# A change to a kernel

A Trainium2 kernel in raw Bass. Each change is traced through the code before it is run; then its result is given, and at the end why.

## The inputs

From the reference program:

~~~python
D_MODEL = 1024
BATCH = 1
SEQ = 1024
DEPTH = 1
HEAD_DIM = 64
ATTN_HEADS = 8
ATTN_KV_HEADS = 2
ATTN_GROUP = ATTN_HEADS // ATTN_KV_HEADS
RET_HEADS = 8
ATTN_WIDTH = ATTN_HEADS * HEAD_DIM
KV_WIDTH = ATTN_KV_HEADS * HEAD_DIM
RET_WIDTH = RET_HEADS * HEAD_DIM
MIX_WIDTH = ATTN_WIDTH + RET_WIDTH
IN_PROJ = ATTN_WIDTH + 2 * KV_WIDTH + 4 * RET_WIDTH
WINDOW = 128
BLOCK = 128
RET_CHUNK = 128
ROPE_THETA = 10000.0
D_FF = -(-8 * D_MODEL // (3 * 256)) * 256
EPS = 1e-6
NEG_INF = -1e30
DIL_GROUPS = ((128, 1), (512, 4), (2048, 16))
N_GROUPS = 3
HEADS_PER_GROUP = 4
N_ATTN_HEADS = N_GROUPS * HEADS_PER_GROUP
ATTN_W = N_ATTN_HEADS * HEAD_DIM
ATTN_OUT_W = HEADS_PER_GROUP * HEAD_DIM
BLK = 128
SGU_CHUNK = 128
SGU_GROUPS = 4
SGU_W = 512
SGU_GROUP_W = SGU_W // SGU_GROUPS
N_BRANCH = 2
IN_W = 3 * ATTN_W + 2 * SGU_W + N_BRANCH * D_MODEL
MEM_LEN = 256
MEM_HEADS = 4
MEM_HEAD_DIM = 128
MEM_W = MEM_HEADS * MEM_HEAD_DIM
D_FF_2 = -(-8 * D_MODEL // (3 * 256)) * 256
def setup_inputs(seed=0):
    out = dict(first_inputs(seed))
    for name, value in second_inputs(seed + 1).items():
        if name != "x":
            out[name + "_2"] = value
    return out
def setup_inputs(seed=0):
    import zlib
    import numpy as np
    out = dict(_drawn_inputs(seed))
    spreads = {}
    factors = {'q_norm_w': 8.0,
     'k_norm_w': 8.0,
     'attn_sink': 8.0,
     'ret_norm_w': 6.138,
     'ffn_norm_w': 3.774,
     'g_mix_2': 6.577,
     'b_gate_2': 4.126,
     'g_sgu_2': 8.0,
     'g_cross_2': 8.0,
     'g_mem_2': 8.0,
     'g_ffn_2': 13.162}
    for name, (base, spread) in spreads.items():
        noise = np.random.default_rng([zlib.crc32(name.encode()), seed]).standard_normal(out[name].shape)
        drawn = base * np.exp(spread * noise) if base else spread * noise
        out[name] = __import__('jax').numpy.asarray(drawn.astype(out[name].dtype))
    for name, factor in factors.items():
        out[name] = (out[name] * factor).astype(out[name].dtype)
    return out
~~~

## The kernel

This version passes the check below. Parts that the changes do not touch are left out, as marked.

~~~python
from contextlib import ExitStack
import numpy as np
import concourse.bass as bass
from concourse import mybir
F32 = mybir.dt.float32
F32R = mybir.dt.float32r
ACT = mybir.ActivationFunctionType
ALU = mybir.AluOpType
AX = mybir.AxisListType
P = 128
S = 1024
D = 1024
KT = D // P
HALF = 512
NB = S // P
FF = 2816
FT = FF // P
# ... lines 18 to 40 left out
FAST = FT - 2
DOWNS = FT // 2
# ... lines 43 to 49 left out
    for kind, b in SEQ:
# ... lines 51 to 73 left out
DONE, SLOT, FREED, PIECE, N_DONE = ffn_tables()
N_SLOT, N_PIECE = len(FREED), len(PIECE)
SLOT_OF = {n: key for key, n in SLOT.items()}
PIECE_OF = {n: key for key, n in PIECE.items()}
def down_tile(i, o):
    return (2 * (o % 8 // 2) + o % 2, o // 8) if i == DOWNS - 1 else (o // 2, o % 2)
V_N1, V_F1, V_GMIX, V_GCROSS, V_GMEM, V_GFFN, V_GFIN = (8 * i for i in range(7))
V_BGATE = 56
V_QN, V_KN = 72, 73
# ... lines 83 to 130 left out
    def __init__(self, sem, n=0):
        self.sem, self.n, self.reg, self.per = sem, n, None, 0
# ... lines 133 to 155 left out
def program(nc, xT, memT, ws, vec, cst, rope, bias, wsp, bsg, outT):
    ctx = ExitStack()
    uses = stage_bank_uses()
    def sem(name):
        return ctx.enter_context(nc.semaphore(name))
    with ctx:
# ... lines 162 to 178 left out
        ACC = sb(ctx, "ACC", [P, 2, HALF])
        SQ = sb(ctx, "SQ", [P, 2, HALF])
        XX = sb(ctx, "XX", [P, 2048])
# ... lines 182 to 202 left out
        with ExitStack() as st:
            H = sb(st, "H", [P, KT, S])
# ... lines 205 to 237 left out
        with ExitStack() as st:
            sb(st, "gap3", [P, KT, S])
            CQ = sb(st, "CQ", [P, 4, S])
            MT = sb(st, "MT", [P, KT, MEM])
            MH = sb(st, "MH", [P, KT, MEM], F32R)
            ML = sb(st, "ML", [P, KT, MEM], F32R)
# ... lines 244 to 246 left out
        PS = ctx.enter_context(nc.psum_tensor("PS", [P, 8, HALF], F32))
        SB, OB, MB = 4, 6, 7
        IDENT, BD, ONES = (CST[:, c:c + P] for c in (C_ID, C_BD, C_ONE))
        def v(col, n=1):
            return VEC[:, col:col + n]
        def half(h):
            return slice(h * HALF, (h + 1) * HALF)
        def blk(b, n=1):
            return slice(b * P, (b + n) * P)
# ... lines 256 to 262 stand in the diff
        full = [sem(f"bank{b}_full") for b in range(6)]
        free = [sem(f"bank{b}_free") for b in range(6)]
        scaled, x_high, x_split = map(sem, ("scaled", "x_high", "x_split"))
        squared, summed = map(sem, ("squared", "summed"))
        col_sum, root, inv_root, spread = map(sem, ("col_sum", "root", "inv_root", "spread"))
        m_full, m_free = map(sem, ("m_full", "m_free"))
        sq_ready, proj_done, rot_read = map(sem, ("sq_ready", "proj_done", "rot_read"))
        scores, masked, negmax, exped, probs = map(sem, ("scores", "masked", "negmax", "exped", "probs"))
        turned, pt_ready, pv_done, o_out = map(sem, ("turned", "pt_ready", "pv_done", "o_out"))
        act_step, dve_step = map(sem, ("act_step", "dve_step"))
        vec_ready = sem("vec_ready")
        r_tab_d, r_tab_a = map(sem, ("r_tab_d", "r_tab_a"))
        r_turned, r_kz, r_kv, r_state, r_qx, r_in, r_si, r_out, r_copied = map(sem, (
            "r_turned", "r_kz", "r_kv", "r_state", "r_qx", "r_in", "r_si", "r_out", "r_copied"))
        r_sq, r_sum, r_root, r_inv, r_spread, r_norm = map(sem, ("r_sq", "r_sum", "r_root", "r_inv", "r_spread", "r_norm"))
        gate_th, gated, turned_heads, rst_made = map(sem, ("gate_th", "gated", "turned_heads", "rst_made"))
        head_inv, key_done, query_root, r_dec = map(sem, ("head_inv", "key_done", "query_root", "r_dec"))
        prod, w_sum, w_high, w_high0, w_low = map(sem, ("prod", "w_sum", "w_high", "w_high0", "w_low"))
        t_made, t_high, t_split = map(sem, ("t_made", "t_high", "t_split"))
        raw_ring = [sem(f"raw_ring{q}") for q in range(6)]
        p1_copied, u2_made, c11_made, v_made, c22_made, w_made, c21_made, c12_made = map(sem, (
            "p1_copied", "u2_made", "c11_made", "v_made", "c22_made", "w_made", "c21_made", "c12_made"))
        th_made, gate_mul, hid_made, hid_high, hid_low, h_added = map(sem, (
            "th_made", "gate_mul", "hid_made", "hid_high", "hid_low", "h_added"))
        diffs, rescaled = map(sem, ("diffs", "rescaled"))
        gelu_sq, gelu_arg, gelu_th, v_root, v_ready, w_masked = map(sem, (
            "gelu_sq", "gelu_arg", "gelu_th", "v_root", "v_ready", "w_masked"))
        ya_val, ya_high, ya_split, ys_val, ys_high, ys_split, mix_read, merged = map(sem, (
            "ya_val", "ya_high", "ya_split", "ys_val", "ys_high", "ys_split", "mix_read", "merged"))
# ... lines 292 to 298 stand in the diff
            return ([(u0, 0), (u0 + 1, 0), (u0, 1), (u0 + 1, 1)]
                    + [(u, h) for u in range(u0 + 2, u1) for h in range(2)])
        SLOTS1 = slots(0, U_WO1)
# ... lines 302 to 305 left out
        def prob(s):
            return XX[:, 768 * (s % 2):768 * (s % 2) + 768].rearrange("p (a b) -> p a b", a=2)
        XI = XX[:, 0:1024].rearrange("p (d j b) -> p d j b", d=2, j=4)
        CST2 = XX[:, 1024:1024 + NCONST - C_DIF1]
# ... lines 310 to 384 left out
        def by_residue(dst, h, g):
            d = (1, 4, 16)[g]
            return dst.rearrange("p (r j) -> p j r", r=d)[:, h * (HALF // d):(h + 1) * (HALF // d), :]
# ... lines 388 to 391 left out
        def p3(c):
            place = (XX[:, 0:512], XX[:, 512:1024], SQ[:, 0])[c % 3]
            return place.rearrange("p (a b) -> p a b", a=2)
        def pt3(c):
            return XX[:, 1024 + 512 * (c % 2):1536 + 512 * (c % 2)].rearrange("p (a b) -> p a b", a=2)
        RAW4 = WRAW[:].rearrange("p j (q c) -> p (j q) c", q=2)
        WHS = WH[:].rearrange("p j (q c) -> p (j q) c", q=2)
# ... lines 399 to 404 stand in the diff
            return raw(PIECE[kind, b, q])
        def raw_loaded(eng, f, kind, b, q):
            r = PIECE[kind, b, q]
# ... lines 408 to 432 left out
        def _(sp):
            for j in range(2):
                sp.dma_start(WRAW[:, j], ws[WS_AT[j]]).then_inc(raw_in[j], 16)
            for u in range(2, U_RK):
                sp.wait_ge(unit_split, 2 * u - 2)
                sp.dma_start(WRAW[:, u % 2], ws[WS_AT[u]]).then_inc(raw_in[u % 2], 16)
            with sp.Fori(U_RK // 2, U_FFN1 // 2) as i:
                for j in range(2):
                    sp.wait_ge(unit_split, 4 * i + 2 * j - 2)
                    sp.dma_start(WRAW[:, j], ws[2 * i + j]).then_inc(raw_in[j], 16)
            def raw_freed(f, r):
                kind, b, q = PIECE_OF[r]
                if kind == "fast" and q == "A11":
                    sp.wait_ge(w_sum, 4 * (FAST * f + b - 2) + SUM_AT["S4"])
                else:
                    name = {"A21": "P7", "A22": "P4", "A12": "P3"}[q] if kind == "fast" else q
                    sp.wait_ge(w_low, N_SLOT * f + SLOT[kind, b, name] + 1)
            def ffn(f, u0):
                for r in range(N_PIECE):
                    kind, b, q = PIECE_OF[r]
                    if r < 4:
                        sp.wait_ge(unit_split, 2 * (u0 - 1 + r // 2))
                    if r >= 6:
                        raw_freed(f, r - 6)
                    if kind == "down":
                        n = 2 * b // 8
                        u = FFN_AT[f] + sum(2 * m + KT for m in PARTS[:n]) + 2 * PARTS[n] + 2 * q
                        c = (2 * b - 8 * n) * P
                        sp.dma_start(raw(r).rearrange("p (u c) -> p u c", u=2),
                                     ws[u:u + 2, :, c:c + 2 * P].rearrange("u p c -> p u c")).then_inc(raw_ring[r % 6], 16)
                    else:
                        n = b // 8
                        u = FFN_AT[f] + sum(2 * m + KT for m in PARTS[:n]) + 2 * (b - 8 * n) + (q in ("A21", "A22"))
                        c = HALF * (q in ("A12", "A22"))
                        sp.dma_start(raw(r), ws[u][:, c:c + HALF]).then_inc(raw_ring[r % 6], 16)
            ffn(0, U_FFN1)
            for j in range(2):
                for q in range(2):
                    raw_freed(0, N_PIECE - 6 + 2 * j + q)
                sp.dma_start(WRAW[:, j], ws[U_FFN1 + j + N_FFN]).then_inc(raw_in[j], 16)
            with sp.Fori(U_FFN1 // 2 + 1, U_FFN2 // 2) as i:
                for j in range(2):
# ... lines 475 to 480 stand in the diff
                pool.wait_ge(raw_in[j], 16 * i + 16)
                if wait_used:
                    pool.wait_ge(full[2 * j + 1], i)
                for q in range(2):
                    c = slice(512 * q, 512 * q + 512)
# ... lines 486 to 516 left out
            def plain(f, b, u0):
                for q in QUARTERS:
# ... lines 519 to 521 left out
                    else:
                        pool.wait_ge(prod, N_DONE * f + FREED[s - 4])
# ... lines 524 to 528 left out
            def fast(f, b):
                at = FAST * f + b - 2
                a11, a21, a22, a12 = (raw_of("fast", b, q) for q in QUARTERS)
                base = N_SLOT * f + SLOT["fast", b, "P1"]
# ... lines 533 to 536 left out
                pool.tensor_tensor(S1, a21, a22, ALU.add).then_inc(w_sum, 1)
# ... lines 538 to 540 left out
                for n, name in enumerate(GROUPS):
# ... lines 542 to 544 left out
                    if name == "P1":
                        pool.wait_ge(w_low, base + 1)
                        pool.wait_ge(w_sum, 4 * at + SUM_AT["S3"])
                        pool.tensor_tensor(a11, S1, a11, ALU.subtract).then_inc(w_sum, 1)
                    if name == "P2":
                        raw_loaded(pool, f, "fast", b, "A12")
                        pool.wait_ge(w_low, base + 3)
                        pool.wait_ge(w_sum, 4 * at + SUM_AT["S2"])
                        pool.tensor_tensor(a12, a12, a11, ALU.subtract).then_inc(w_sum, 1)
            def ffn(f, u0):
                for kind, b in SEQ:
                    if kind == "plain":
                        plain(f, b, u0)
                    elif kind == "fast":
                        fast(f, b)
                    else:
                        for q in range(4):
                            s = SLOT["down", b, q]
# ... lines 563 to 572 stand in the diff
                pool.wait_ge(raw_in[j], 16 * i + 16)
                for q in range(2):
                    c = slice(512 * q, 512 * q + 512)
                    pool.wait_ge(prod, FREED[N_SLOT - 4 + 2 * j + q])
                    pool.tensor_tensor(WH[:, j, c], WRAW[:, j, c], ONES[:, 0:1].to_broadcast((P, 512)), ALU.mult).then_inc(hi_split, 1)
                    pool.wait_ge(hi_split, 4 * i + 2 * j + q + 1)
                    pool.tensor_tensor(WL[:, j, c], WRAW[:, j, c], WH[:, j, c].bitcast(F32), ALU.subtract).then_inc(unit_split, 1)
            with pool.Fori(i + 1, U_FFN2 // 2) as i:
# ... lines 581 to 586 stand in the diff
            def products(bank, j, kts, rh, rl, wcol=0, cols=HALF, hook=None, split=None):
                for n, kt in enumerate(kts):
                    if split is not None and n in (0, 4):
                        pe.wait_ge(unit_split, split - 1 + n // 4)
                    if hook is not None:
                        hook(kt)
                    w = slice(wcol + n * P, wcol + (n + 1) * P)
# ... lines 594 to 596 left out
                    last = pe.matmul(out, WL[:, j, w], rh(kt), start=False, stop=(n == len(kts) - 1))
                last.then_inc(full[bank], 1)
            def unit_half(u, h, hook=None):
# ... lines 600 to 602 left out
                products(bank, j, range(KT), lambda kt: XH[:, kt, half(h)], lambda kt: XL[:, kt, half(h)], hook=hook,
                         split=None if h else 2 * u + 2)
            def first_units(u0, xs, k=None, between=None):
                for h in range(2):
                    for u in (u0, u0 + 1):
                        bank = 2 * (u % 2) + h
# ... lines 609 to 619 stand in the diff
                            j = u % 2
                            bank = 2 * j + h
                            w = blk(kt)
# ... lines 623 to 628 left out
                            last = pe.matmul(PS[:, bank], WH[:, j, w], XL[:, kt, half(h)], start=False, stop=(kt == KT - 1))
                            if kt == KT - 1:
                                last.then_inc(full[bank], 1)
            def norm_sums(k, h):
                pe.wait_ge(summed, 2 * h + 2 if not k else 16 * k + 4 if h else 16 * k - 4 if k in (2, 5) else 16 * k + 3)
                for b in range(4 * h, 4 * h + 4):
                    last = pe.matmul(PS[:, MB, b:b + 1], ACC[:, b // 4, blk(b % 4)], ONES[:, 0:1], start=True, stop=True)
                last.then_inc(col_sum, 1)
            def norm_spread(k, h):
                pe.wait_ge(inv_root, 2 * k + h + 1)
                for b in range(4 * h, 4 * h + 4):
                    last = pe.matmul(PS[:, OB + h, blk(b % 4)], STAT[:, 8 + b:9 + b].to_broadcast((P, P)), IDENT,
                                     start=True, stop=True)
                last.then_inc(spread, 1)
# ... lines 643 to 864 left out
            def ffn(f, u0, xs, k):
# ... lines 866 to 871 left out
                def plain(b):
                    first = 4 * b
                    if b == 0:
                        for bank in range(4):
                            pe.wait_ge(free[bank], uses[u0][bank])
                    else:
                        pe.wait_ge(x_split, xs + 16)
                        pe.wait_ge(free[4], uses[u0][4])
                        pe.wait_ge(free[5], uses[u0][5])
                    for h in range(2):
                        for kt in range(KT):
# ... lines 883 to 885 left out
                            for m in range(2):
# ... lines 887 to 898 left out
                                if kt == KT - 1 or (h, kt, m) == (1, 3, 1):
                                    last.then_inc(prod, 1)
                def fast(b):
                    at = FAST * f + b - 2
                    pe.wait_ge(hid_made, 44 * f + 2 * (b - 2) + 2)
                    for name in GROUPS:
                        bank = 4 * (b % 2) + GROUP_BANK[name]
                        if b % 2 and name in ("P1", "P6", "P2", "P7"):
                            pe.wait_ge(h_added, 16 * DOWNS * f + 16 * ((b - 3) // 2) + 13 + GROUP_BANK[name])
# ... lines 908 to 920 left out
                        last.then_inc(prod, 1)
                def down(i):
                    ends = i == DOWNS - 1
                    pe.wait_ge(hid_low, 44 * f + 4 * i + (3 if ends else 4))
                    for o in range(16):
                        t, h = down_tile(i, o)
                        bank = o % 4 if ends else 4 + o % 4
                        s = SLOT["down", i, t // 2]
                        if o >= 4:
                            pe.wait_ge(h_added, 16 * DOWNS * f + 16 * i + o - 3)
                        if ends and o == 8:
                            pe.wait_ge(hid_low, 44 * f + 4 * i + 4)
                        pe.wait_ge(w_low, split + s + 1)
# ... lines 934 to 941 stand in the diff
                    elif kind == "fast":
# ... lines 943 to 951 stand in the diff
                g, b, j = place(s)
                _, K, _ = QKV[g % 2]
                Q = QKV[g % 2][0]
# ... lines 955 to 1125 left out
            def scores3(c):
                j, b = c // 8, c % 8
                if c < 2:
                    for k in range(4):
                        pe.wait_ge(free[k], uses[U_CO][k])
                    pe.wait_ge(vm_copied, 4)
# ... lines 1132 to 1184 left out
            norm_spread(4, 0)
            norm_sums(4, 1)
            ffn(1, U_FFN2, XS_F2, 4)
            norm_spread(5, 1)
        @block.scalar
        def _(act):
            nsq = Count(squared)
            nm = Count(m_full)
            nx = Count(x_high)
            nsc = Count(scaled)
# ... lines 1195 to 1201 stand in the diff
                               bias=v(V_EPS)).then_inc(root, 1)
            def high(dst, src, scale=1.0):
                act.activation(dst, src, ACT.Copy, scale=scale).then_inc(x_high, 1)
# ... lines 1205 to 1211 stand in the diff
                    high(XH[:, n % 8, half(n // 8)], XX[:, (n % 2) * HALF:(n % 2 + 1) * HALF])
            def square(t, h, bank, use):
                act.wait_ge(free[bank], use + 1)
                act.wait_ge(summed, nsq.n - 1)
                act.activation(SQ[:, nsq.n % 2], H[:, t, half(h)], ACT.Square).then_inc(squared, 1)
# ... lines 1217 to 1226 left out
            for q in range(4):
                act.dma_start(x_piece(H, q), x_piece(xT, q)).then_inc(x_part[q], 16)
# ... lines 1229 to 1234 left out
            def x_square(q):
                if q >= 2:
                    act.wait_ge(summed, q - 1)
                act.activation(x_squares(q), x_piece(H, q), ACT.Square).then_inc(squared, 1)
            def rst_copy(h):
                act.wait_ge(spread, h + 1)
                act.activation(RST[h], PS[:, OB + h], ACT.Copy).then_inc(rst_made, 1)
# ... lines 1242 to 1253 left out
            act.wait_ge(summed, 4)
            act.dma_start(XX[:, 1536:1920], cst[:, C_MASK:C_MASK + 3 * P]).then_inc(mask_in, 16)
            def evacuate1(g):
# ... lines 1257 to 1266 left out
                if kind == "g":
                    if g - 2 >= 2 * U_RG:
                        act.wait_ge(gated, g - 2 - 2 * U_RG + 1)
                    act.activation(SQ[:, p], d, ACT.Tanh, scale=0.5).then_inc(gate_th, 1)
                else:
                    scale = {"r": 0.125, "R": 1.0}.get(kind)
# ... lines 1273 to 1376 left out
            def r_roots(h):
                act.wait_ge(r_sum, h + 1)
                act.activation(r_stat(h), PS[:, 3 + h, 0:32], ACT.Sqrt, scale=1.0 / 64, bias=v(V_EPS)).then_inc(r_root, 1)
# ... lines 1380 to 1386 left out
            for n in range(16):
                kt, h = n % 8, n // 8
                if n == 4:
                    r_square(1)
                    act.dma_start(H[:, 0:4], xT[:, 0:4]).then_inc(x_in, 16)
                    act.dma_start(H[:, 4:8], xT[:, 4:8]).then_inc(x_in2, 16)
# ... lines 1393 to 1397 left out
            def residual(u0, k):
                if k is None:
                    return
                with act.Fori(0, 3) as i:
                    nsq.loop(i, 4)
                    for j in range(2):
                        for h in range(2):
                            bank = 2 * j + h
                            act.wait_ge(free[bank], i + (uses[u0][bank] + 1))
                            act.wait_ge(summed, nsq.at(1))
                            act.activation(SQ[:, h], H[:, 2 * i + j, half(h)], ACT.Square).then_inc(squared, 1)
# ... lines 1409 to 1411 left out
            def vm_copy(n):
                act.wait_ge(vm_turned, n + 1)
                act.activation(VM[:, :, blk(n)], PS[:, 4, 0:2 * P].rearrange("p (a b) -> p a b", a=2),
                               ACT.Copy).then_inc(vm_copied, 1)
            def ffn(f, k):
                hid, bases = 44 * f, N_DONE * f
                def high_part(s):
                    kind, b, name = SLOT_OF[s]
                    act.wait_ge(prod, bases + FREED[s - 4])
# ... lines 1421 to 1427 left out
                    act.activation(WHS[:, s % 4], weight(s), ACT.Copy).then_inc(w_high, 1)
# ... lines 1429 to 1432 left out
                def tanh(b, h, src):
                    if b:
                        act.wait_ge(hid_low, hid + 2 * (b - 1) + h + 1)
                    act.activation(TH2[:, h], src, ACT.Tanh, scale=0.5).then_inc(th_made, 1)
                def hidden_high(b, h):
                    act.wait_ge(hid_made, hid + 2 * b + h + 1)
                    act.activation(HH[:, b % 2, half(h)], TH2[:, h], ACT.Copy).then_inc(hid_high, 1)
                def t_highs(kt):
                    base = 16 * f + 4 * kt
                    act.wait_ge(t_made, base + 1)
                    act.activation(XH[:, kt, half(1)], XX[:, 0:HALF], ACT.Copy).then_inc(t_high, 1)
# ... lines 1444 to 1449 stand in the diff
                        norm_root(k, 1)
                    act.wait_ge(scaled, nsc.n + 1)
                    nsc.n += 1
                    high(plain_input(kt, h)[0], scaled_input(kt, h))
                act.wait_ge(prod, bases + DONE["plain", 0, "g0"])
                tanh(0, 0, PS[:, 0])
                t_highs(0)
                act.wait_ge(prod, bases + DONE["plain", 0, "g1"])
# ... lines 1458 to 1465 left out
                act.wait_ge(prod, bases + DONE["plain", 1, "u1"])
# ... lines 1467 to 1472 left out
                for kind, b in SEQ[2:]:
                    if kind == "fast":
                        at, first = FAST * f + b - 2, 4 * (b % 2)
                        for name in GROUPS:
                            done = DONE[kind, b, name]
                            high_parts(done)
                            act.wait_ge(prod, bases + done)
                            if name == "P1":
                                act.wait_ge(gate_mul, hid + 2 * b - 1)
                                act.activation(P1C, PS[:, first], ACT.Copy).then_inc(p1_copied, 1)
# ... lines 1483 to 1490 left out
                                if b % 2:
                                    hidden_high(b, 1)
                        continue
# ... lines 1494 to 1513 stand in the diff
            act.wait_ge(x_split, XS_GMIX + 16)
            act.dma_start(BIAS[:, 0], bias[:, 0:4]).then_inc(bias_in0, 16)
            act.dma_start(BIAS[:, 1], bias[:, 4:8]).then_inc(bias_in1, 16)
            nm.n = MB0
            scratch = XX[:, 1536:1792]
            def evacuate2(k):
# ... lines 1520 to 1524 left out
                if kind in "qkv":
# ... lines 1526 to 1534 left out
                    act.activation(by_residue(dst, h, g), src, ACT.Copy,
                                   scale=0.125 if kind == "q" else 1.0).then_inc(free[bank], 1)
                elif kind in "su":
# ... lines 1538 to 1542 left out
                    act.activation(SQ[:, h], d, ACT.Square, scale=float(np.sqrt(0.044715))).then_inc(gelu_sq, 1)
                else:
# ... lines 1545 to 1547 left out
                    act.activation(TH[:, n, half(h)], d, ACT.Tanh, scale=0.5, bias=v(V_BGATE + 8 * n)).then_inc(free[bank], 1)
# ... lines 1549 to 1555 left out
            def copy_turned2(s):
# ... lines 1557 to 1560 left out
                act.activation(PT2[:, s % 2].rearrange("p a b -> p (a b)")[:, 0:nk * 2 * P], flat[:, 0:nk * 2 * P],
                               ACT.Copy).then_inc(pt_ready, 1)
# ... lines 1563 to 1567 left out
            def copy_mb(k, n):
# ... lines 1569 to 1580 left out
                act.activation(dst, src, ACT.Copy).then_inc(m_free, 1)
# ... lines 1582 to 1656 left out
            for t in range(8):
# ... lines 1658 to 1663 left out
                if t == 1:
                    act.wait_ge(mem_sum, 1)
                    act.activation(STAT[:, 40:42], PS[:, MB, 0:2], ACT.Sqrt, scale=1.0 / D, bias=v(V_EPS)).then_inc(mem_root, 1)
                if t == 3:
                    act.wait_ge(mem_val, 1)
                    act.activation(MH[:].rearrange("p a b -> p (a b)"), XX[:], ACT.Copy).then_inc(mem_high, 1)
# ... lines 1670 to 1672 left out
            for n in range(3, 8):
# ... lines 1674 to 1677 left out
                else:
# ... lines 1679 to 1681 left out
                    if n >= 6:
                        act.wait_ge(vm_turned, n - 5)
                    act.activation(ACC[:, u % 2, 0:MEM], PS[:, bank, 0:MEM], ACT.Copy).then_inc(free[bank], 1)
# ... lines 1685 to 1689 left out
            for n in range(4):
                for h in range(2):
# ... lines 1692 to 1694 left out
                    act.activation(CQ[:, n, half(h)], PS[:, bank], ACT.Copy, scale=128 ** -0.5).then_inc(free[bank], 1)
# ... lines 1696 to 1700 left out
            for c in range(18):
# ... lines 1702 to 1709 left out
                if c >= 2:
# ... lines 1711 to 1714 left out
                    act.activation(pt3(a), PS[:, 4 + a % 2].rearrange("p (a b) -> p a b", a=2),
                                   ACT.Copy).then_inc(pt_ready, 1)
# ... lines 1717 to 1719 left out
            for n in range(4):
                u = U_CO + n
                for second in (1, 0):
                    for h in range(2):
                        bank = 4 + h if second else 2 * (u % 2) + h
                        square(2 * n + second, h, bank, uses[u][bank])
                        if (n, second, h) == (3, 0, 0):
# ... lines 1727 to 1737 stand in the diff
            nsm = Count(summed)
            nx = Count(x_high)
            nsc = Count(scaled)
# ... lines 1741 to 1744 left out
            def add_squares():
                h = nsm.n % 2
                dve.wait_ge(squared, nsm.at() + 1)
                dve.tensor_tensor(ACC[:, h], ACC[:, h], SQ[:, h], ALU.add).then_inc(summed, 1)
                nsm.n += 1
            def clear_sums():
                link(dve.memset(ACC[:], 0.0))
            def low(dst, src, hi, scale=None):
                dve.wait_ge(x_high, nx.n + 1)
                nx.n += 1
                if scale is None:
                    ins = dve.tensor_tensor(dst, src, hi.bitcast(F32), ALU.subtract)
                else:
                    ins = dve.scalar_tensor_tensor(out=dst, in0=src, scalar=scale, in1=hi.bitcast(F32),
                                                   op0=ALU.mult, op1=ALU.subtract)
                ins.then_inc(x_split, 1)
# ... lines 1761 to 1771 stand in the diff
                        if nx.n:
                            dve.wait_ge(x_split, nx.n)
                        dve.scalar_tensor_tensor(out=XX[:, (n % 2) * HALF:(n % 2 + 1) * HALF], in0=H[:, kt, half(h)],
                                                 scalar=v(gain + kt), in1=PS[:, OB + h], op0=ALU.mult,
                                                 op1=ALU.mult).then_inc(scaled, 1)
                        nsc.n += 1
                    if n:
                        m = n - 1
                        if n == 16:
                            dve.wait_ge(scaled, nsc.n)
                        low(XL[:, m % 8, half(m // 8)], XX[:, (m % 2) * HALF:(m % 2 + 1) * HALF],
                            XH[:, m % 8, half(m // 8)])
# ... lines 1784 to 1794 left out
            def x_sums(q):
                dve.wait_ge(squared, q + 1)
# ... lines 1797 to 1799 left out
                if q % 2:
                    dve.wait_ge(summed, q)
                    link(dve.tensor_tensor(acc, acc, a, ALU.add))
                    a = acc
                dve.tensor_tensor(acc, a, sq[:, 1], ALU.add).then_inc(summed, 1)
# ... lines 1805 to 1815 left out
            def rooted1(g):
# ... lines 1817 to 1819 left out
                dve.wait_ge(rst_made, h + 1)
# ... lines 1821 to 1828 left out
                dve.tensor_tensor(ACC[:, g % 2], PS[:, bank], RST[h], ALU.mult).then_inc(free[bank], 1)
            def finish1(g):
# ... lines 1831 to 1836 left out
                if kind == "g":
                    dve.wait_ge(gate_th, g - 2 * U_RG + 1)
                    dve.scalar_tensor_tensor(out=RG[:, u - U_RG, half(h)], in0=r, scalar=1.0, in1=a,
                                             op0=ALU.add, op1=ALU.mult).then_inc(gated, 1)
# ... lines 1841 to 1844 left out
                else:
                    scale = {"q": v(V_QN), "k": v(V_KN), "r": 0.125}[kind]
# ... lines 1847 to 2014 left out
            def add_result(t, h, bank, use):
                dve.wait_ge(full[bank], use + 1)
                x = H[:, t, half(h)]
                dve.tensor_tensor(x, x, PS[:, bank], ALU.add).then_inc(free[bank], 1)
            def residual(u0, k=None):
                sums = k is not None
                with dve.Fori(0, 3 if sums else 4) as i:
                    if sums:
                        nsm.loop(i, 4)
                    for j in range(2):
                        for h in range(2):
                            bank = 2 * j + h
                            dve.wait_ge(full[bank], i + (uses[u0][bank] + 1))
                            t = H[:, 2 * i + j, half(h)]
                            dve.tensor_tensor(t, t, PS[:, bank], ALU.add).then_inc(free[bank], 1)
                            if sums:
                                dve.wait_ge(squared, nsm.at() + 1)
                                dve.tensor_tensor(ACC[:, h], ACC[:, h], SQ[:, h], ALU.add).then_inc(summed, 1)
                                nsm.n += 1
                if sums:
                    nsm.end(3)
                    for t in (6, 7):
                        for h in range(2):
                            bank = 2 * ((u0 + t) % 2) + h
                            add_result(t, h, bank, uses[u0 + t][bank])
# ... lines 2040 to 2046 stand in the diff
                        kt, h = n % 8, n // 8
                        if n == 2:
                            norm_inverse(k, 1)
                        if kt == 0:
                            dve.wait_ge(spread, 2 * k + h + 1)
                        dve.scalar_tensor_tensor(out=scaled_input(kt, h), in0=H[:, kt, half(h)], scalar=v(gain + kt),
                                                 in1=PS[:, OB + h], op0=ALU.mult, op1=ALU.mult).then_inc(scaled, 1)
# ... lines 2054 to 2060 left out
                def t_sums(kt):
                    base = 16 * f + 4 * kt
                    t1, t3, t2, t4 = (XX[:, HALF * n:HALF * (n + 1)] for n in range(4))
                    b11, b12, b21, b22 = (SC[:, kt, n] for n in range(4))
                    if kt:
                        dve.wait_ge(t_split, base)
                    dve.tensor_tensor(t1, b12, b11, ALU.subtract).then_inc(t_made, 1)
                    dve.tensor_tensor(t3, b22, b12, ALU.subtract).then_inc(t_made, 1)
                    dve.wait_ge(t_made, base + 1)
                    dve.tensor_tensor(t2, b22, t1, ALU.subtract).then_inc(t_made, 1)
                    dve.wait_ge(t_made, base + 3)
                    dve.tensor_tensor(t4, b21, t2, ALU.subtract).then_inc(t_made, 1)
                    dve.wait_ge(t_high, base + 1)
                    dve.tensor_tensor(XL[:, kt, half(1)], t1, XH[:, kt, half(1)].bitcast(F32), ALU.subtract).then_inc(t_split, 1)
                    for n, (t, at) in enumerate(((t3, 2), (t2, 0), (t4, 4))):
                        dve.wait_ge(t_high, base + n + 2)
# ... lines 2077 to 2089 left out
                def plain_half(b, h):
                    gate(b, h, PS[:, 4 * b + h])
                    dve.wait_ge(prod, bases + DONE["plain", b, ("u0", "u1")[h]])
# ... lines 2093 to 2104 left out
                for kind, b in SEQ[2:]:
                    if kind == "fast":
                        at, first = FAST * f + b - 2, 4 * (b % 2)
                        for name in GROUPS[1:]:
                            bank = PS[:, first + GROUP_BANK[name]]
                            dve.wait_ge(prod, bases + DONE[kind, b, name])
                            if name == "P6":
                                dve.wait_ge(p1_copied, at + 1)
                                dve.tensor_tensor(U2V, P1C, bank, ALU.add).then_inc(u2_made, 1)
                            if name == "P2":
                                dve.wait_ge(u2_made, at + 1)
                                dve.tensor_tensor(P1C, P1C, bank, ALU.add).then_inc(c11_made, 1)
                            if name == "P7":
                                dve.tensor_tensor(VV, U2V, bank, ALU.add).then_inc(v_made, 1)
                                dve.wait_ge(c11_made, at + 1)
                                gate(b, 0, P1C)
                            if name == "P5":
                                dve.wait_ge(v_made, at + 1)
                                dve.tensor_tensor(C22, VV, bank, ALU.add).then_inc(c22_made, 1)
                                dve.tensor_tensor(U2V, U2V, bank, ALU.add).then_inc(w_made, 1)
                            if name == "P4":
                                dve.tensor_tensor(C21, VV, bank, ALU.add).then_inc(c21_made, 1)
                                dve.wait_ge(c21_made, at + 1)
                                hidden(b, 0, C21)
                            if name == "P3":
                                dve.wait_ge(w_made, at + 1)
                                dve.tensor_tensor(U2V, U2V, bank, ALU.add).then_inc(c12_made, 1)
# ... lines 2132 to 2139 left out
                        continue
                    ends = b == DOWNS - 1
                    if ends:
# ... lines 2143 to 2162 stand in the diff
                nsm.n += 16
# ... lines 2164 to 2171 stand in the diff
                dve.wait_ge(scores, s + 1)
                if (s - 32) % 16 == 0:
                    dve.wait_ge((bias_in0, bias_in1, bias_in0)[g], (16, 16, 32)[g])
# ... lines 2175 to 2178 left out
                dve.tensor_tensor(p, PS[:, SB:SB + 2, 0:nk], BIAS[:, g % 2, 2 * j:2 * j + 2, 2 * P - nk:2 * P],
                                  ALU.add).then_inc(masked, 1)
# ... lines 2181 to 2183 left out
            def merge2(s):
# ... lines 2185 to 2190 left out
                if g == 0:
                    if s == 32:
                        dve.wait_ge(h_out, 16)
# ... lines 2194 to 2208 left out
                dve.tensor_tensor(yz, yz, match(part), ALU.add).then_inc(o_out, 1)
# ... lines 2210 to 2286 left out
            for i in range(8):
                u = U_GATE + 3 * i + 2
                j = u % 2
                for h in range(2):
# ... lines 2291 to 2300 left out
                    dve.tensor_tensor(mg(i)[:, half(h)], t0, t1, ALU.add).then_inc(merged, 1)
# ... lines 2302 to 2329 left out
            for c in range(20):
# ... lines 2331 to 2341 left out
                if c >= 4:
                    a = c - 4
                    dve.wait_ge(pv_done, 80 + a + 1)
                    dve.tensor_copy(CQ[:, 2 * (a // 8):2 * (a // 8) + 2, blk(a % 8)],
                                    PS[:, OB + a % 2, 0:2 * P].rearrange("p (a b) -> p a b", a=2)).then_inc(o_out, 1)
# ... lines 2347 to 2352 left out
            for n in range(4):
                u = U_CO + n
                for second in (1, 0):
                    for h in range(2):
                        bank = 4 + h if second else 2 * (u % 2) + h
                        add_result(2 * n + second, h, bank, uses[u][bank])
# ... lines 2359 to 2373 stand in the diff
def pad(u):
    return np.pad(u, ((0, 0), (0, 0), (0, 1024 - u.shape[2]))) if u.shape[2] < 1024 else u
def ffn_units(gate, up, down):
# ... lines 2377 to 2401 left out
    both = np.empty((16, P, 1024), w2.dtype)
# ... lines 2403 to 2430 left out
def kernel(**inputs):
# ... lines 2432 to 2444 left out
    outT = nc.dram_tensor("outT", (P, KT, S), F32, kind="ExternalOutput").ap()
    program(nc, outT=outT, **aps)
# ... lines 2447 to 2449 left out
~~~

## The check

Each version is built for the chip and then run in the instruction-level simulator with its race detector on. The run must end, and the outputs must be finite and agree with the reference within bounds. A version can fail by a data race, a semaphore race, a deadlock, NaN or inf, wrong values, a read of memory that it has not written, or a refusal by the build. The simulator fills memory that was never written with NaN and refuses most reads of bytes that still belong to an earlier tile. The race detector takes semaphore waits and drains, with what follows from them, as order. Queue order serves between TensorE's matmuls and transposes, except in the row-tile case below; on another engine it does not order a compute instruction's write after an earlier compute instruction's read, whatever the distance. It also counts as data races, when nothing orders them, two engines on one PSUM bank and 32-partition quadrant, reads included; two matmuls from different row tiles of one tiling mode into one bank and quadrant; and two Pool instructions in which different Q7 cores both read or both write the same 16 partitions, the cores being counted from each operand's start partition. A wait on an engine's compute instruction covers its earlier compute instructions. Most reads of SBUF or PSUM bytes last written under another tensor's name are refused, padding included.

## Change 1, to the kernel above

~~~diff
--- before.py
+++ after.py
@@ -256,7 +256,7 @@
         H_DRAM = nc.dram_tensor("h_spill", (P, KT, S), F32, kind="Internal").ap()
         vec_in, x_in, rope_in, mask_in, cst2_in, xr_in = map(sem, ("vec_in", "x_in", "rope_in", "mask_in", "cst2_in", "xr_in"))
         x_in2, bias_in0, bias_in1, sgu_in, mem_in = map(sem, ("x_in2", "bias_in0", "bias_in1", "sgu_in", "mem_in"))
-        h_out, y_out = map(sem, ("h_out", "y_out"))
+        h_out, y_out, y_out_pool = map(sem, ("h_out", "y_out", "y_out_pool"))
         x_part = [sem(f"x_part{q}") for q in range(4)]
         raw_in = [sem("raw_in0"), sem("raw_in1")]
         hi_split, unit_split = map(sem, ("hi_split", "unit_split"))
@@ -292,7 +292,7 @@
         h_back = [sem(f"h_back{i}") for i in range(4)]
         mem_sq, mem_sum, mem_root, mem_inv, mem_spread, mem_val, mem_high, mem_split = map(sem, (
             "mem_sq", "mem_sum", "mem_root", "mem_inv", "mem_spread", "mem_val", "mem_high", "mem_split"))
-        vm_turned, vm_copied, final = map(sem, ("vm_turned", "vm_copied", "final"))
+        vm_turned, vm_copied, final, final_pool, gained = map(sem, ("vm_turned", "vm_copied", "final", "final_pool", "gained"))
         block = ctx.enter_context(nc.Block())
         XS_N1, XS_Y1, XS_F1, XS_GMIX, XS_MG, XS_CR, XS_YC, XS_F2 = 0, 16, 32, 48, 64, 80, 96, 104
         def slots(u0, u1):
@@ -399,6 +399,8 @@
         WLS = WL[:].rearrange("p j (q c) -> p (j q) c", q=2)
         TH2, P1C, S1 = SQ, ACC[:, 0], ACC[:, 1]
         U2V, VV, C21, C22 = (XX[:, HALF * n:HALF * (n + 1)] for n in range(4))
+        FINAL_POOL = [(kt, 0) for kt in range(4, 8)] + [(kt, 1) for kt in range(5, 8)]
+        RFIN = [XX[:, 0:HALF], XX[:, HALF:2 * HALF]]
         def raw(r):
             return RAW4[:, r % 6] if r % 6 < 4 else RAWX[:, r % 6 - 4]
         def raw_of(kind, b, q):
@@ -475,6 +477,10 @@
                     sp.wait_ge(unit_split, 4 * i + 2 * j - 2)
                     sp.dma_start(WRAW[:, j], ws[2 * i + (j + N_FFN)]).then_inc(raw_in[j], 16)
             ffn(1, U_FFN2)
+            for kts, h, n in ((slice(4, 8), 0, 4), (slice(5, 7), 1, 6), (slice(7, 8), 1, 7)):
+                sp.wait_ge(final_pool, n)
+                sp.dma_start(outT[:, kts, half(h)], H[:, kts, half(h)]).then_inc(y_out_pool, 16)
+            sp.wait_ge(y_out_pool, 48)
         @block.gpsimd
         def _(pool):
             def split_unit(i, j, wait_used):
@@ -563,10 +569,10 @@
                             pool.wait_ge(w_high, (N_SLOT - 8) * f + s - 7)
                             low_part(f, s)
                 base = 16 * (2 + 3 * f) - 12
-                for n in range(8):
+                for n in range(14):
                     pool.wait_ge(squared, base + n + 1)
                     pool.wait_ge(summed, base + n)
-                    pool.tensor_tensor(ACC[:, 0], ACC[:, 0], SQ[:, n % 2], ALU.add).then_inc(summed, 1)
+                    pool.tensor_tensor(ACC[:, n // 8], ACC[:, n // 8], SQ[:, n % 2], ALU.add).then_inc(summed, 1)
             ffn(0, U_FFN1)
             i = U_FFN1 // 2
             for j in range(2):
@@ -581,6 +587,11 @@
                 for j in range(2):
                     split_unit(i, j, True)
             ffn(1, U_FFN2)
+            for n, (kt, h) in enumerate(FINAL_POOL):
+                pool.wait_ge(rst_made, 3 + h)
+                pool.wait_ge(gained, n + 1)
+                x = H[:, kt, half(h)]
+                pool.tensor_tensor(x, x, RFIN[h], ALU.mult).then_inc(final_pool, 1)
         @block.tensor
         def _(pe):
             nm = Count(m_full)
@@ -609,11 +620,15 @@
                         if uses[u][bank]:
                             pe.wait_ge(free[bank], uses[u][bank])
                     lag = 3 if h or k == 3 or u0 == 0 else 0
+                    if k == 2:
+                        pe.wait_ge(h_added, 16 * DOWNS - 1 + h)
                     for m in range(KT + lag):
                         for u, kt in ((u0, m), (u0 + 1, m - lag)):
                             if not 0 <= kt < KT:
                                 continue
-                            if k is not None and h == 0 and u == u0 and kt == 3:
+                            if (k, h, u - u0, kt) == (2, 0, 0, 3):
+                                norm_sums(k, 1)
+                            if k is not None and h == 0 and u == u0 and kt == (6 if k == 2 else 3):
                                 norm_spread(k, 1)
                             if between is not None and u == u0:
                                 between(h, kt)
@@ -934,8 +949,10 @@
                         for n in range(2):
                             last = three(bank, s, 2 * P * (t % 2) + n * P, HH[:, n, half(h)], HL[:, n, half(h)], n == 0, n == 1)
                         last.then_inc(prod, 1)
-                        if ends and o == 11:
+                        if ends and o == 10:
                             norm_sums(k + 1, 0)
+                        if ends and o == 12:
+                            norm_spread(k + 1, 0)
                 for kind, b in SEQ:
                     if kind == "plain":
                         plain(b)
@@ -943,9 +960,8 @@
                         fast(b)
                     else:
                         down(b)
-                norm_spread(k + 1, 0)
-                norm_sums(k + 1, 1)
-                pe.wait_ge(h_added, 16 * DOWNS * (f + 1))
+                if f:
+                    norm_sums(k + 1, 1)
             residual(U_WO1, XS_Y1, 1, second_half)
             ffn(0, U_FFN1, XS_F1, 1)
             def scores2(s):
@@ -1195,7 +1211,7 @@
             def load_sqrt():
                 act.activation(STAT[:, 57:58], v(V_EPS), ACT.Sqrt)
             def norm_root(k, h):
-                if h == 0:
+                if h == 0 and k not in (2, 5):
                     load_sqrt()
                 act.wait_ge(col_sum, 2 * k + h + 1)
                 act.activation(STAT[:, 4 * h:4 * h + 4], PS[:, MB, 4 * h:4 * h + 4], ACT.Sqrt, scale=1.0 / D,
@@ -1205,7 +1221,7 @@
                 nx.n += 1
             def norm_high(k, first=0, last=16):
                 for n in range(first, last):
-                    if n == 2 and k != 3:
+                    if n == 6 and k != 3:
                         norm_root(k, 1)
                     act.wait_ge(scaled, nsc.n + 1)
                     nsc.n += 1
@@ -1444,6 +1460,13 @@
                     act.wait_ge(t_made, base + 4)
                     for n, at in ((1, 2), (2, 0), (3, 4)):
                         act.activation(TR[:, kt, at], XX[:, HALF * n:HALF * (n + 1)], ACT.Copy).then_inc(t_high, 1)
+                def final_gain(n):
+                    kt, h = FINAL_POOL[n]
+                    x = H[:, kt, half(h)]
+                    act.activation(x, x, ACT.Copy, scale=v(V_GFIN + kt)).then_inc(gained, 1)
+                def final_roots(h):
+                    act.wait_ge(spread, 10 + h + 1)
+                    act.activation(RFIN[h], PS[:, OB + h], ACT.Copy).then_inc(rst_made, 1)
                 for n in range(16):
                     kt, h = n % 8, n // 8
                     if n == 2:
@@ -1494,20 +1517,29 @@
                     for o in range(16):
                         high_parts(DONE[kind, b, o])
                         if b == DOWNS - 1:
+                            if o == 0:
+                                load_sqrt()
                             act.wait_ge(h_added, 16 * DOWNS * f + 16 * b + o + 1)
                             act.wait_ge(summed, nsq.n - 1)
                             t, h = down_tile(b, o)
                             act.activation(SQ[:, nsq.n % 2], H[:, t, half(h)], ACT.Square).then_inc(squared, 1)
                             nsq.n += 1
-                            if o == 12:
+                            if o == 10:
                                 norm_root(k + 1, 0)
+                            if o >= 13 and not f:
+                                norm_high(2, o - 13, o - 12)
+                            if f and 8 <= o < 12:
+                                final_gain(o - 8)
+                            if f and o >= 13:
+                                final_gain(o - 9)
+                            if f and o == 12:
+                                final_roots(0)
                     if b < DOWNS - 1:
                         act.wait_ge(prod, bases + DONE[kind, b, 15])
                         for h in range(2):
                             hidden_high(2 * b + 2, h)
             residual(U_WO1, 1)
             ffn(0, 1)
-            norm_high(2, 0, 3)
             act.dma_start(H_DRAM, H[:]).then_inc(h_out, 16)
             norm_high(2, 3)
             act.wait_ge(h_out, 16)
@@ -1727,11 +1759,14 @@
                             norm_root(4, 0)
             ffn(1, 4)
             norm_root(5, 1)
-            for q in range(4):
-                h, kts = q // 2, slice(4 * (q % 2), 4 * (q % 2) + 4)
-                act.wait_ge(final, 4 * q + 4)
-                act.dma_start(outT[:, kts, half(h)], H[:, kts, half(h)]).then_inc(y_out, 16)
-            act.wait_ge(y_out, 64)
+            act.wait_ge(final, 4)
+            act.dma_start(outT[:, 0:4, half(0)], H[:, 0:4, half(0)]).then_inc(y_out, 16)
+            act.wait_ge(spread, 12)
+            act.activation(RFIN[1], PS[:, OB + 1], ACT.Copy).then_inc(rst_made, 1)
+            for kts, n in ((slice(0, 3), 7), (slice(3, 5), 9)):
+                act.wait_ge(final, n)
+                act.dma_start(outT[:, kts, half(1)], H[:, kts, half(1)]).then_inc(y_out, 16)
+            act.wait_ge(y_out, 48)
         @block.vector
         def _(dve):
             nst = Count(dve_step)
@@ -1761,11 +1796,11 @@
             def norm_inverse(k, h):
                 dve.wait_ge(root, 2 * k + h + 1)
                 dve.reciprocal(STAT[:, 8 + 4 * h:12 + 4 * h], STAT[:, 4 * h:4 * h + 4]).then_inc(inv_root, 1)
-            def norm_scale(k, gain):
-                for n in range(17):
+            def norm_scale(k, gain, first=0, last=17):
+                for n in range(first, last):
                     if n < 16:
                         kt, h = n % 8, n // 8
-                        if n == 2:
+                        if n == (6 if k == 2 else 2):
                             norm_inverse(k, 1)
                         if kt == 0:
                             dve.wait_ge(spread, 2 * k + h + 1)
@@ -2040,7 +2075,13 @@
                             add_squares()
                             if (t, h) == (7, 0):
                                 norm_inverse(k, 0)
-            def ffn(f, k, gain):
+            def final_norm(kt, h):
+                if kt == 0:
+                    dve.wait_ge(rst_made, 3 + h)
+                x = H[:, kt, half(h)]
+                dve.scalar_tensor_tensor(out=x, in0=x, scalar=v(V_GFIN + kt), in1=PS[:, OB + h], op0=ALU.mult,
+                                         op1=ALU.mult).then_inc(final, 1)
+            def ffn(f, k, gain, early):
                 hid, bases = 44 * f, N_DONE * f
                 for n in range(17):
                     if n < 16:
@@ -2143,20 +2184,22 @@
                         dve.wait_ge(w_low, N_SLOT * f + SLOT["fast", FT - 1, "P5"] + 1)
                         clear_sums()
                     base = 16 * (k + 1) + 4 - 16
-                    for o in range(17):
-                        if o < 16:
-                            t, h = down_tile(b, o)
-                            bank = o % 4 if ends else 4 + o % 4
-                            dve.wait_ge(prod, bases + DONE[kind, b, o])
-                            dve.tensor_tensor(H[:, t, half(h)], H[:, t, half(h)], PS[:, bank], ALU.add).then_inc(h_added, 1)
-                        if ends and o >= 9:
-                            if o == 9:
-                                dve.wait_ge(summed, base + 8)
-                            dve.wait_ge(squared, base + o)
-                            dve.wait_ge(summed, base + o - 1)
-                            dve.tensor_tensor(ACC[:, 1], ACC[:, 1], SQ[:, (o - 1) % 2], ALU.add).then_inc(summed, 1)
-                        if ends and o == 13:
+                    for o in range(16):
+                        t, h = down_tile(b, o)
+                        bank = o % 4 if ends else 4 + o % 4
+                        dve.wait_ge(prod, bases + DONE[kind, b, o])
+                        dve.tensor_tensor(H[:, t, half(h)], H[:, t, half(h)], PS[:, bank], ALU.add).then_inc(h_added, 1)
+                        if ends and o == 11:
                             norm_inverse(k + 1, 0)
+                        if ends and o in (13, 14, 15):
+                            early(o - 13)
+                    if ends:
+                        for n in (14, 15):
+                            dve.wait_ge(squared, base + n + 1)
+                            dve.wait_ge(summed, base + n)
+                            dve.tensor_tensor(ACC[:, 1], ACC[:, 1], SQ[:, n % 2], ALU.add).then_inc(summed, 1)
+                            if n == 14:
+                                early(3)
                     if not ends:
                         for h in range(2):
                             hidden_low(2 * b + 2, h)
@@ -2164,8 +2207,8 @@
             dve.wait_ge(x_in, 16)
             dve.wait_ge(x_in2, 16)
             residual(U_WO1, 1)
-            ffn(0, 1, V_F1)
-            norm_scale(2, V_GMIX)
+            ffn(0, 1, V_F1, lambda n: norm_scale(2, V_GMIX, n, n + 1))
+            norm_scale(2, V_GMIX, 4)
             def soft2(s):
                 g, b, j = place(s)
                 nk = 2 * P if has_prev(s) else P
@@ -2359,15 +2402,10 @@
                         add_squares()
                         if (n, second, h) == (3, 0, 0):
                             norm_inverse(4, 0)
-            ffn(1, 4, V_GFFN)
-            for h in range(2):
-                dve.wait_ge(spread, 10 + h + 1)
-                for kt in range(KT):
-                    if (h, kt) == (0, 2):
-                        norm_inverse(5, 1)
-                    x = H[:, kt, half(h)]
-                    dve.scalar_tensor_tensor(out=x, in0=x, scalar=v(V_GFIN + kt), in1=PS[:, OB + h], op0=ALU.mult,
-                                             op1=ALU.mult).then_inc(final, 1)
+            ffn(1, 4, V_GFFN, lambda n: final_norm(n, 0))
+            norm_inverse(5, 1)
+            for kt in range(5):
+                final_norm(kt, 1)
 def tiles(w, perm=None):
     k, n = w.shape
     return w.reshape(k // P, P, n // P, P).transpose(2, 1, 0, 3).reshape(n // P, P, k // P * P)
~~~

### Trace

1. The diff, hunk by hunk.
- Semaphores `y_out_pool`, `final_pool`, `gained` are added.
- `FINAL_POOL` (7 tiles) and `RFIN` (XX columns 0:512 and 512:1024) are added.
- SP stores the Pool tiles in three DMAs.
- Pool sums squares n = 0..13 instead of 0..7, into `ACC[:, n // 8]`; after ffn(1) it multiplies 7 tiles of H by RFIN.
- PE `first_units`, k = 2: new `h_added` waits, `norm_sums(2, 1)` at kt 3, `norm_spread(2, 1)` at kt 6.
- PE down: `norm_sums(k+1, 0)` moves to o 10 (bank 7), `norm_spread(k+1, 0)` to o 12 (bank 6). The tail keeps `norm_sums` only for f = 1 and drops the final `h_added` wait.
- ACT: `load_sqrt` moves to o 0, the h = 1 root to n 6, the h = 0 root to o 10. `norm_high` pieces (f = 0), `final_gain` and `final_roots` (f = 1) enter the down loop. The output tail is rewritten.
- DVE: `norm_scale` takes a range, `early` calls are added, sums shrink to n = 14, 15, and the final pass shrinks to kt 0..4 of half 1.

2. Do the sum counts agree? For f = 0, Pool's base is 16*2-12 = 20, and DVE's is 16*2+4-16 = 20. Pool brings `summed` to 34. DVE waits for 34, makes 35, then waits for 35 and makes 36. PE waits for 28 at h = 0 and 36 at h = 1. For f = 1 both bases are 68, and 76 and 84 are waited for. SQ slots are n % 2 with an even base. The DVE `clear_sums` precedes the first add to H, whose `h_added` precedes square 0. The counts close.

3. Does the o 10 to 13 chain cycle, f = 0? PE issues o = 10, then waits for `summed` 28, which needs squares 0..7. ACT at o = 10 waits for `h_added` of o = 10, squares, then waits for `col_sum` 5. DVE adds o = 11, whose product PE issues after the sums, then waits for `root` 5. PE issues o = 12, then waits for `inv_root` 5. DVE at o = 13 waits for `spread` 5. Each wait is met by an earlier stage.

4. Do the early scales cycle? At o = 14, DVE runs n = 1 and `low` of tile 0, which needs ACT's high from o = 13. That ACT trip needs `h_added` of o = 13 and `summed` 32; both come earlier. At o = 15, ACT waits for `summed` 34, which is Pool's last. After sum 14, DVE's n = 3 needs the high of n = 2, issued after square 15, and square 15 does not need sum 14. No cycle.

5. Does `first_units` overwrite unread banks? Last down tiles use `o % 4`: o 12..15 are banks 0..3. For h = 0 the units take banks 0 and 2, and o = 14 gives `h_added` 175. For h = 1 banks 1 and 3 need 176. The added `16 * DOWNS - 1 + h` is 175 and 176. `norm_sums(2, 1)` at kt 3 gives `col_sum` 6 before ACT and DVE need the root at n = 6; `norm_spread` at kt 6 precedes kt 7, whose `low` is behind DVE's `spread` 6 wait. Bank 7 is read by root(2, 0) before square 11, and the sums wait for 36, so that access is ordered.

6. Do ACT and DVE meet in bank 6 for f = 1? ACT's `final_roots(0)` waits for `spread` 11 and copies bank 6 to `RFIN[0]`. DVE's `final_norm(0, 0)` waits for `rst_made` 3; the two `rst_copy` increments make 2 first. Further uses of that semaphore may be in omitted lines. Ordered on what is printed. Bank 7 is handled the same way with 4.

7. Output counts: `final` reaches 4 for half 0 and 9 for half 1; ACT waits for 4, 7, 9 and then `y_out` 48 for three DMAs. Pool reaches 7; SP waits for 4, 6, 7 and then 48. The slices cover kt 0:4, 4:8 of half 0 and 0:3, 3:5, 5:7, 7:8 of half 1. All eight tiles of each half are stored.

8. Is the in-place gain ordered after the square that reads the same tile? In ACT's loop the order is `act.wait_ge(summed, nsq.n - 1)`, `act.activation(SQ[...], H[:, t, half(h)], ACT.Square)`, then `final_gain`. That function has no wait: `act.activation(x, x, ACT.Copy, scale=...)`, writing H.
- o = 8: index 0 is (4, 0), squared at o = 4. The wait at o = 8 is for 68+8-1 = 75, meaning sums 0..6 are done, so square 4 is done. Closed.
- o = 11: index 3 is (7, 0), squared at o = 7; the wait is 78, sums 0..9. Closed.
- o = 13: index 13-9 = 4 is `FINAL_POOL[4]` = (5, 1). `down_tile` gives t = 2*(5//2)+1 = 5, h = 13//8 = 1. That is exactly the tile the Square just issued on this trip reads.

9. What stands between those two instructions at o = 13, f = 1? `nsq.n += 1` is Python only; o == 10 is false; `norm_high` is for f = 0; the 8..11 branch is false. The next ACT instruction is the Copy that writes H[:, 5, half 1]. The nearby wait for `summed` ≥ 80 came before the Square and covers squares 0..11. Nothing between them waits for `squared` 82 or for `summed` 82. The Trainium skill on VectorE says that its drain is not a data fence. For ScalarE it says that back-to-back ACTIVATEs overlap by about 93 ns. The stated check gives no order from ACT's queue to a write after an earlier read.

10. Does it recur? At o = 14, index 5 is (6, 1), and the tile is t = 6, h = 1: the same pairing. At o = 15, index 6 is (7, 1), again the tile just squared. All three half-1 gains write a tile whose Square is immediately ahead with no wait.

11. Other neighbours: Pool's multiply waits for `gained` n + 1 and `rst_made`, so it follows the gain. DVE's `final_norm(0..3, 0)` follow `rst_made` 3, which covers ACT squares through 12. XX for RFIN was last used in the fast blocks, behind the `hid_low` waits that gate the down products. The H spill DMA follows ACT's wait for all 176 adds.

12. Weighing: no cycle, count error or wrong coverage shows. The write after read between Square and the in-place Copy on ACT, at (5, 1), (6, 1), (7, 1) in ffn(1), is present on every schedule. Values would probably come out right, but the race detector should report it. The forecast is a data race.

Verdict before the run: it fails with a data race (chance of passing: 6 in 100).

### Result

The version passed the check. It also gave the right result on a Trainium2 chip.

## Why change 1 passed

A near version failed with a data race:

~~~text
PsumBankConflict: PSUM bank conflict (core 0): Activation READ(PS) and the earlier DVE READ(PS) both use PSUM bank 6, partitions 0-31, and nothing orders them: the earlier instruction is DVE instruction #2407 and engine Activation is only synchronized with DVE instructions through #2406.
[cut]
~~~

From that version to this one:

~~~diff
--- before.py
+++ after.py
@@ -1533,5 +1533,5 @@
                             if f and o >= 13:
                                 final_gain(o - 9)
-                            if f and o == 14:
+                            if f and o == 12:
                                 final_roots(0)
                     if b < DOWNS - 1:
@@ -2078,5 +2078,5 @@
             def final_norm(kt, h):
                 if kt == 0:
-                    dve.wait_ge(spread, 10 + h + 1)
+                    dve.wait_ge(rst_made, 3 + h)
                 x = H[:, kt, half(h)]
                 dve.scalar_tensor_tensor(out=x, in0=x, scalar=v(V_GFIN + kt), in1=PS[:, OB + h], op0=ALU.mult,
~~~

The easiest place to break is bank 6 in `ffn(1)`. ACT copies it in `final_roots(0)`, and DVE reads it in `final_norm`. `dve.wait_ge(rst_made, 3 + h)` makes DVE wait for ACT's copy. Two reads still conflict, by the stated check and by the Trainium skill on PSUM.

The near version waited only for `spread`, and ACT copied at `o == 14`. There ACT had waited for `h_added` of o = 14. That covers DVE's add, likely #2406, but not the `early(1)` read of bank 6 after it, likely #2407. The message names ACT and DVE reads of bank 6.

A move ahead of `o == 14` is needed too. DVE's first `final_norm` follows add 13, so an ACT copy held behind add 14 would leave each engine waiting for the other (not run). At 12, PE's spread follows product 12, and its `inv_root` wait covers DVE's earlier uses of the bank. Bank 7 follows the same pattern: `rst_made` 4 precedes DVE's read.

The ACT Square, then in-place Copy, of (5, 1), (6, 1) and (7, 1) passes without a printed wait. The likely reason is that Copy itself reads exactly the tile that it overwrites in place, the same tile the Square read. The run does not show which rule cleared it.

The trace in hindsight. Step 12 went wrong, on the race that it inferred from steps 9 and 10. The tile arithmetic of steps 8 to 10 is right: `final_gain(o - 9)` at o = 13 writes the tile just squared, with no printed wait. The false part is the step 12 forecast that the detector "should report it".

The stated rule, that queue order outside TensorE does not order a write after an earlier read, was applied to an in-place Copy over exactly the tile the Square read. The passing result contradicts that use. Step 9 also took the 93 ns overlap of ACTIVATEs as danger, without asking which element the Copy could write before the Square had read it. The Trainium skill gives ACT strict FIFO and one element per cycle per lane, which suggests none here.

Step 6 closed the real hazard correctly, but did not test why `final_roots(0)` must stand before o = 14. The counts in steps 2, 5, 7 and 8 recount correctly.

To carry over. When a change gives ACT a copy of a PSUM bank that DVE also reads, check that a wait orders the two reads, and that the copy's place in ACT's queue does not sit behind DVE work that waits for it.
